# A change to a kernel

A Trainium2 kernel in raw Bass. Each change is traced through the code before it is run; then its result is given, and at the end why.

## The inputs

From the reference program:

~~~python
D_MODEL = 1024
BATCH = 1
SEQ = 1024
DEPTH = 1
D_MIX = D_MODEL
CONV_WIDTH = D_MIX // 2
CONV_K = 3
RWKV_WIDTH = D_MIX - CONV_WIDTH
RWKV_HEAD = 64
RWKV_HEADS = RWKV_WIDTH // RWKV_HEAD
LORA_DECAY = 64
LORA_ICLR = 64
LORA_GATE = 128
RWKV_COLS = 3 * RWKV_WIDTH + LORA_DECAY + LORA_ICLR + LORA_GATE
IN_COLS = 3 * CONV_WIDTH + RWKV_COLS
N_EXPERTS = 32
TOP_K = 4
D_FF = D_MODEL
SWIGLU_LIMIT = 7.0
SWIGLU_ALPHA = 1.702
EXPERT_BLOCK = 128
RMS_EPS = 1e-5
GN_EPS = 64e-5
kernel_name = "hybrid_shortconv_rwkv7_moe_block"
_drawn_inputs = setup_inputs
def setup_inputs(seed: int = 0) -> dict:
    key = jax.random.key(seed)
    ks = jax.random.split(key, 26)
    f32 = jnp.float32
    L, D, H, N = DEPTH, D_MODEL, RWKV_HEADS, RWKV_HEAD
    def nrm(k, shape, scale):
        return jax.random.normal(k, shape, f32) * scale
    return {
        "x": nrm(ks[0], (BATCH, SEQ, D), 1.0),
        "norm_mix_w": 1.0 + nrm(ks[1], (L, D), 0.02),
        "w_in": nrm(ks[2], (L, D, IN_COLS), D ** -0.5),
        "conv_w": nrm(ks[3], (L, CONV_K, CONV_WIDTH), CONV_K ** -0.5),
        "mu_shift": jax.random.uniform(ks[4], (L, RWKV_COLS), f32, 0.0, 1.0),
        "w0": jax.random.uniform(ks[5], (L, RWKV_WIDTH), f32, -6.0, 1.0),
        "w_decay_up": nrm(ks[6], (L, LORA_DECAY, RWKV_WIDTH), 0.1),
        "a0": nrm(ks[7], (L, RWKV_WIDTH), 0.3),
        "w_iclr_up": nrm(ks[8], (L, LORA_ICLR, RWKV_WIDTH), 0.1),
        "w_gate_up": nrm(ks[9], (L, LORA_GATE, RWKV_WIDTH), LORA_GATE ** -0.5),
        "k_k": 0.85 + nrm(ks[10], (L, RWKV_WIDTH), 0.05),
        "k_a": 1.0 + nrm(ks[11], (L, RWKV_WIDTH), 0.05),
        "r_k": nrm(ks[12], (L, H, N), 0.1),
        "ln_x_w": 1.0 + nrm(ks[13], (L, RWKV_WIDTH), 0.02),
        "ln_x_b": nrm(ks[14], (L, RWKV_WIDTH), 0.02),
        "w_out": nrm(ks[15], (L, D_MIX, D), D_MIX ** -0.5),
        "norm_ffn_w": 1.0 + nrm(ks[16], (L, D), 0.02),
        "router_w": nrm(ks[17], (L, D, N_EXPERTS), D ** -0.5),
        "router_b": nrm(ks[18], (L, N_EXPERTS), 0.01),
        "gu_w": nrm(ks[19], (L, N_EXPERTS, D, 2 * D_FF), D ** -0.5),
        "gu_b": nrm(ks[20], (L, N_EXPERTS, 2 * D_FF), 0.01),
        "dn_w": nrm(ks[21], (L, N_EXPERTS, D_FF, D), D_FF ** -0.5),
        "dn_b": nrm(ks[22], (L, N_EXPERTS, D), 0.01),
        "norm_final_w": 1.0 + nrm(ks[23], (D,), 0.02),
    }
def setup_inputs(seed=0):
    import zlib
    import numpy as np
    out = dict(_drawn_inputs(seed))
    spreads = {}
    factors = {'ln_x_b': 3.048, 'gu_b': 8.0, 'dn_b': 8.0, 'norm_final_w': 2.907}
    for name, (base, spread) in spreads.items():
        noise = np.random.default_rng([zlib.crc32(name.encode()), seed]).standard_normal(out[name].shape)
        drawn = base * np.exp(spread * noise) if base else spread * noise
        out[name] = __import__('jax').numpy.asarray(drawn.astype(out[name].dtype))
    for name, factor in factors.items():
        out[name] = (out[name] * factor).astype(out[name].dtype)
    return out
~~~

## The kernel

This version passes the check below. Parts that the changes do not touch are left out, as marked.

~~~python
import concourse.bass as bass
from concourse import mybir
from contextlib import ExitStack
import math
import numpy as np
FP = mybir.dt.float32
I32 = mybir.dt.int32
ALU = mybir.AluOpType
ACT = mybir.ActivationFunctionType
AX = mybir.AxisListType
P = 128
T = 1024
D = 1024
KT = D // P
TT = T // P
HALF = 512
# ... lines 17 to 23 left out
E = 32
TOPK = 4
F = 1024
C = 160
REST = C - P
SIZES = [P, 144, C]
PIECES = P // REST
PW = D // PIECES
ENTRY = 2 + 2 * PIECES
ROUNDS = -(-T // C)
LIST = ROUNDS * C
# ... lines 35 to 42 left out
NWM = 54
# ... lines 44 to 75 left out
class Chain:
    def __init__(self, eng, sem, base=0):
        self.eng, self.sem, self.base, self.n = eng, sem, base, 0
    def link(self, ins):
        self.n += 1
        ins.then_inc(self.sem, 1)
        self.eng.wait_ge(self.sem, self.base + self.n)
def build(nc, x, w_in_t, prm_d, lora_d, wgate_d, normw_d, w_out, router_w, router_b, gub_d, gu_w, dn_w,
          dn_b, consts_d, list0_d, entry_d, out, conv_d, bonus_d, xn_d, acc_d, list_d):
    ctx = ExitStack()
    with ctx:
        def sem(name):
            return ctx.enter_context(nc.semaphore(name))
        def sb(name, shape, dt=FP):
            return ctx.enter_context(nc.sbuf_tensor(name, shape, dt))
        arena = sb("arena", [P, 196 * 256])
        def at(kb, *shape):
            n = math.prod(shape)
            o = int(kb * 256)
            v = arena[:, o:o + n]
            if len(shape) == 2:
                v = v.rearrange("p (a b) -> p a b", b=shape[1])
            elif len(shape) == 3:
                v = v.rearrange("p (a b c) -> p a b c", b=shape[1], c=shape[2])
            elif len(shape) == 4:
                v = v.rearrange("p (a b c d) -> p a b c d", b=shape[1], c=shape[2], d=shape[3])
            return v
        ps = ctx.enter_context(nc.psum_tensor("ps", [P, 8, HALF], FP))
        cst = sb("cst", [P, K_MIX])
        prm = sb("prm_sb", [P, NPRM])
        omka = sb("omka", [P, RT])
        stat = sb("stat", [P, 3, TT])
        cL = sb("cL", [P, RT, NCH])
        ident = cst[:, K_ID:K_ID + P]
        ones2 = cst[:, K_ONES2:K_ONES2 + P]
        xs = at(0, TT, D)
        sqj = at(32, D)
# ... lines 113 to 118 left out
        xnT = at(96, KT, T)
        win = at(128, 3, KT * P)
# ... lines 121 to 142 left out
        centre = sb("centre", [P, P])
        woA, woB = at(80, RT, D), at(176, RT, D)
        h_sb = at(96, TT, D)
        xres = [at(64 + 4 * s, D) for s in range(2)]
        sqj2 = at(72, D)
        xn2 = [at(76, D), at(172, D)]
# ... lines 149 to 165 stand in the diff
        spare = sb("spare", [P, 1])
        gsum = sb("gsum", [P, TT])
        slot_f = sb("slot_f", [P, TOPK])
        slot_i = sb("slot_i", [P, TT, TOPK], I32)
        entry = sb("entry", [P, TT, TOPK, ENTRY], I32)
# ... lines 171 to 177 stand in the diff
        xg = at(48, D)
        xg2 = at(52, PW)
        xT = at(136, KT, C)
        actT = at(144, KT, C)
        dnb, dnb2 = at(152, D), at(156, PW)
        Yt = at(160, D)
        Y2 = at(164, PW)
        gub = at(168, E * 2 * KT)
        gub1 = at(170, E * 2 * KT)
        gt, lt, sgm = ([at(172 + 2 * k + s, C) for s in range(2)] for k in range(3))
        idx_g = sb("idx_g", [P, 2], I32)
        idx_g2 = sb("idx_g2", [P, 2], I32)
        idx_s = sb("idx_s", [P, 2], I32)
        idx_s2 = sb("idx_s2", [P, 2], I32)
        hf = at(0, TT, D)
        fin = at(32, TT, D)
        nw3 = at(186, D)
        sqj3 = at(68, D)
# ... lines 196 to 245 left out
        s_xz, s_sz = sem("xg_zero"), sem("sizes_ready")
# ... lines 247 to 258 left out
        s_hot, s_rank, s_rku, s_slot = sem("experts_chosen"), sem("ranks"), sem("ranks_used"), sem("slots")
# ... lines 260 to 262 left out
        s_wt = [sem(f"expert_w{u}") for u in range(6)]
        s_ig, s_gx, s_is, s_sc = (sem("gather_list_in"), sem("tokens_gathered"), sem("scatter_list_in"),
                                  sem("rows_scattered"))
        s_xt, s_xe, s_gu, s_gd, s_g1, s_gs, s_act = (sem("xT"), sem("xT_copied"), sem("gu"), sem("gu_read"), sem("glu"),
                                                     sem("glu_sigmoid"), sem("act_ready"))
        s_dn, s_db, s_yr, s_ye, s_l1 = sem("dn"), sem("dn_bias_in"), sem("y_rows"), sem("dn_read"), sem("lin")
        s_md = sem("experts_done")
# ... lines 270 to 277 stand in the diff
        def iclr_products(i):
            return 8 * i + 2 if i else 2
        def norm_products(i):
            return 8 * i + 4
        def bonus_products(i):
            return 8 * i + 8 if i < RT - 1 else 8 * i + 6
        def weights_of(e, u):
            src = gu_w if u < 4 else dn_w
            o = u * HALF if u < 4 else (u - 4) * HALF
            return src[bass.ds(e, 1), :, o:o + HALF].rearrange("a (k p) n -> p (a k) n", p=P)
        def rounds(eng, body):
            body(0)
            eng.wait_ge(s_flag, 1)
            with eng.Fori(1, ROUNDS) as r:
                need = eng.value_load(flags[0:1, bass.ds(r, 1)], min_val=0, max_val=1)
                with eng.If(need > 0):
# ... lines 294 to 298 left out
        def _(sp):
# ... lines 300 to 313 left out
            with sp.Fori(1, RT) as i:
                for j in range(3):
                    sp.wait_ge(s_pcv, 6 * i + 2 * j - 4)
                    sp.dma_start(win[:, (NR + j) % 3, :],
                                 w_in_t[bass.ds(NR + 3 * i + j, 1)].rearrange("a p n -> (a p) n")
                                 ).then_inc(s_wcv[j], 16)
            sp.wait_ge(s_z, 2)
            def stage_bkv(c, s):
                sp.dma_start(BKc[s], BK[:, :, bass.ds(c, 1), :, :].rearrange("p r c k t -> p (r c) k t")
                             ).then_inc(s_st[s], 16)
                sp.dma_start(Vc[s], V[:, :, bass.ds(c * L, L)]).then_inc(s_st[s], 16)
            def stage_ar(c, s):
                sp.dma_start(ARc[s], AR[:, :, bass.ds(c, 1), :, :].rearrange("p r c k t -> p (r c) k t")
# ... lines 327 to 336 left out
            with sp.Fori(0, NCH // 2 - 1) as it:
# ... lines 338 to 353 left out
            for u in range(3):
                sp.dma_start(wslot[u], weights_of(0, u)).then_inc(s_wt[u], 16)
# ... lines 356 to 370 left out
            def bias_in(e):
                row = dn_b[e:e + 1, :] if isinstance(e, int) else dn_b[bass.ds(e, 1), :]
                sp.dma_start(dnb, row.to_broadcast([P, D])).then_inc(s_db, 16)
                for g in range(PIECES):
                    sp.dma_start(dnb2[g * REST:(g + 1) * REST, :],
                                 row[:, g * PW:(g + 1) * PW].to_broadcast([REST, PW])).then_inc(s_db, 16)
            sp.wait_ge(s_lg, TT)
            sp.dma_start(gub, gub_d).then_inc(s_mi, 16)
            bias_in(0)
            sp.dma_start(nw3, normw_d[1]).then_inc(s_fi, 16)
# ... lines 381 to 386 stand in the diff
                with sp.Fori(lo, E) as e:
                    for u in range(6):
                        n = r * E + e
                        if u < 4:
                            sp.wait_ge(s_gu, 8 * n + 2 * u - 6)
# ... lines 392 to 398 stand in the diff
            for g in range(GROUPS):
                lo, hi = g * GROUP, (g + 1) * GROUP
                sp.dma_start(hf[:, lo:hi, :], acc_d[lo * P:hi * P, :].rearrange("(t p) n -> p t n", p=P)
                             ).then_inc(s_x[g], 16)
            for t in range(TT):
                sp.wait_ge(s_o, t + 1)
                sp.dma_start(out[t * P:(t + 1) * P, :], fin[:, t, :]).then_inc(s_out[t % 2], 16)
            for k in range(2):
                sp.wait_ge(s_out[k], 16 * TT // 2)
        @block.gpsimd
# ... lines 409 to 415 stand in the diff
                pool.dma_start(bonus_d[i], bonus_st[:, i % 2, :]).then_inc(s_bo[i % 2], 16)
                if i == 0:
                    pool.dma_start(list_d, list0_d).then_inc(s_l0, 16)
            for k in range(2):
                pool.wait_ge(s_bo[k], 16 * RT // 2)
            with pool.Fori(0, RT) as i:
                pool.wait_ge(s_cd, 2 * i + 3)
                pool.dma_start(conv_d[bass.ds(i, 1)].rearrange("a p n -> (a p) n"), conv_st[:, 0, :]).then_inc(s_cvo, 16)
                pool.wait_ge(s_cvo, 16 * i + 16)
                pool.sem_inc(s_cvr, 1)
            pool.wait_ge(s_z, 2)
            bd1 = cst[:, K_M1T:K_M1T + L].unsqueeze(1).to_broadcast([P, RT, L])
            i2 = cst[:, K_ID2:K_ID2 + L].unsqueeze(1).to_broadcast([P, RT, L])
            with pool.Fori(0, NCH // 2) as it:
                for s in range(2):
# ... lines 431 to 433 left out
                    nc.gpsimd.tensor_tensor(TTst[s], TTst[s], i2, ALU.add).then_inc(s_tt0[s], 1)
# ... lines 435 to 446 left out
            for t in range(TT):
                pool.wait_ge(s_slot, t + 1)
                for k in range(TOPK):
                    pool.indirect_dma_start(list_d, bass.IndirectOffsetOnAxis(ap=slot_i[:, t, k:k + 1], axis=0),
                                            entry[:, t, k, :], None).then_inc(s_ls, 16)
            pool.wait_ge(s_ls, 16 * TT * TOPK)
# ... lines 453 to 455 left out
            def list_in(e, r, big, little, sem_in):
                o = e * LIST + r * C
                pool.dma_start(big[:, :], list_d[bass.ds(o, P), 0:2]).then_inc(sem_in, 16)
                pool.dma_start(little[:, :], list_d[bass.ds(o + P, REST), 2:ENTRY].rearrange("j (g c) -> g j c", c=2)
                               ).then_inc(sem_in, 16)
            def gather(e, r, m):
                pool.wait_ge(s_gx, 32 * m)
                pool.sem_inc(s_pool_apart, 1)
# ... lines 464 to 466 left out
                pool.sem_inc(s_pool_apart, 1)
                pool.indirect_dma_start(xg, None, xn_d, bass.IndirectOffsetOnAxis(ap=idx_g[:, 0:1], axis=0),
                                        bounds_check=T - 1, oob_is_err=False).then_inc(s_gx, 16)
                pool.indirect_dma_start(xg2, None, xn_pieces, bass.IndirectOffsetOnAxis(ap=idx_g2[:, 0:1], axis=0),
                                        bounds_check=PIECES * T - 1, oob_is_err=False).then_inc(s_gx, 16)
            def rows_out(e, r, free):
                n = r * E + e
                gather(e + 1, r, r * (E + 1) + e + 1)
                if not free:
                    pool.wait_ge(s_sc, 32 * n)
                    pool.sem_inc(s_scr, 1)
                list_in(e, r, idx_s, idx_s2, s_is)
                pool.wait_ge(s_is, 32 * n + 32)
                pool.wait_ge(s_yr, 3 * n + 3)
                pool.sem_inc(s_pool_apart, 1)
                pool.indirect_dma_start(acc_d, bass.IndirectOffsetOnAxis(ap=idx_s[:, 0:1], axis=0), Yt, None,
                                        compute_op=ALU.add).then_inc(s_sc, 16)
                pool.indirect_dma_start(acc_pieces, bass.IndirectOffsetOnAxis(ap=idx_s2[:, 0:1], axis=0), Y2, None,
                                        compute_op=ALU.add).then_inc(s_sc, 16)
            def expert_rows(r):
                gather(0, r, r * (E + 1))
                if isinstance(r, int):
                    pool.wait_ge(s_ai, 16 * TT)
                    rows_out(0, r, True)
                    with pool.Fori(1, E) as e:
                        rows_out(e, r, False)
                else:
                    with pool.Fori(0, E) as e:
# ... lines 495 to 498 left out
            pool.sem_inc(s_md, 1)
        @block.scalar
        def _(act):
# ... lines 502 to 504 left out
            def evacuate_act(t):
                act.wait_ge(s_tr, 2 * t + 1)
                for k in range(4):
                    last = nc.scalar.activation(xnT[:, k, t * P:(t + 1) * P],
                                                ps[:, 4 + 2 * (t % 2), k * P:(k + 1) * P], ACT.Copy,
                                                scale=prm[:, NWM + k:NWM + k + 1])
# ... lines 511 to 535 left out
            def norm_root(i):
                for h in range(2):
                    act.wait_ge(s_pm, norm_products(i) + h + 1)
                    nc.scalar.activation(W8[:, h * HALF:(h + 1) * HALF], ps[:, 6 + h, :], ACT.Sqrt).then_inc(s_nr, 1)
            for i in range(RT):
# ... lines 541 to 556 left out
                nc.scalar.activation(W3, W2, ACT.Exp, scale=-KAPPA).then_inc(s_ex, 1)
                nc.scalar.activation(W1, W1, ACT.Exp, scale=-KAPPA).then_inc(s_ex, 1)
                act.wait_ge(s_ex, 3 * i + 1)
                nc.scalar.activation(W2, W2, ACT.Exp, scale=KAPPA).then_inc(s_ex, 1)
# ... lines 561 to 566 left out
            with act.Fori(0, RT) as i:
                for h in range(2):
# ... lines 569 to 573 left out
                    nc.scalar.copy(ccs[:, h * HALF:(h + 1) * HALF], ps[:, ring_pair(NR) + h, :]).then_inc(s_ccp, 1)
            lo, hi = slice(0, N), slice(N, P)
            act.wait_ge(s_z, 2)
            with act.Fori(0, NCH // 2) as it:
# ... lines 578 to 605 left out
                for s in range(2):
# ... lines 607 to 610 left out
                    nc.scalar.copy(YF[:, :, bass.ds((2 * it + s) * L, L)],
                                   ps[:, 4 * s + 1, 0:RT * L].rearrange("p (r i) -> p r i", i=L)).then_inc(s_yc[s], 1)
            def square(i):
                for h in range(2):
                    act.wait_ge(s_cn, 2 * i + h + 1)
                    nc.scalar.activation(gn_sq[i % 2][:, h * HALF:(h + 1) * HALF], ps[:, 2 * (i % 2) + h, :],
                                         ACT.Square).then_inc(s_ysq, 1)
            square(0)
            for i in range(RT):
# ... lines 620 to 625 left out
                for h in range(2):
                    act.wait_ge(s_vp, 2 * i + h + 1)
                    nc.scalar.activation(gn_sd[i % 2][:, h * HALF:(h + 1) * HALF], ps[:, 4 + h, :], ACT.Ln,
                                         bias=gneps[:, :], scale=1.0 / N).then_inc(s_va, 1)
                act.wait_ge(s_va, 2 * i + 2)
                nc.scalar.activation(gn_sd[i % 2], gn_sd[i % 2], ACT.Exp, scale=-0.5).then_inc(s_sd, 1)
            for t in range(TT + 2):
# ... lines 633 to 638 left out
                if t >= 2:
                    u = t - 2
                    act.wait_ge(s_ex2, u + 1)
                    nc.scalar.activation(gates[:, u, :], gates[:, u, :], ACT.Exp, accum_out=gsum[:, u:u + 1]
# ... lines 643 to 652 left out
            gate, gate2 = idx_s[:, 1:2].bitcast(FP), idx_s2[:, 1:2].bitcast(FP)
            def copy_xT(m):
                for q in range(2):
                    act.wait_ge(s_xt, 3 * m + q + 1)
                    nc.scalar.copy(xT[:, 4 * q:4 * q + 4, 0:P], ps[:, 4 + q, :].rearrange("p (k c) -> p k c", c=P)
                                   ).then_inc(s_xe, 1)
                act.wait_ge(s_xt, 3 * m + 3)
                nc.scalar.copy(xT.rearrange("p (g k) c -> p k g c", k=2)[:, :, :, P:C],
                               ps[:, 7, 0:2 * P].rearrange("p (k g j) -> p k g j", k=2, g=PIECES)).then_inc(s_xe, 1)
            def expert_act(r):
                copy_xT(r * (E + 1))
                with act.Fori(0, E) as e:
                    n = r * E + e
                    for f in range(KT):
                        act.wait_ge(s_g1, 8 * n + f + 1)
# ... lines 668 to 679 stand in the diff
                    act.wait_ge(s_x[g], 32)
                    act.wait_ge(s_sq2, TT + t)
                    nc.scalar.activation(sqj3, hf[:, t, :], ACT.Square, accum_out=stat3[:, 0, t:t + 1]
                                         ).then_inc(s_sq2, 1)
                act.wait_ge(s_ms2, TT + g + 1)
                w = slice(g * GROUP, (g + 1) * GROUP)
                nc.scalar.activation(stat3[:, 1, w], stat3[:, 1, w], ACT.Sqrt).then_inc(s_rt2, 1)
        @block.vector
        def _(dve):
            ch = Chain(dve, s_dv)
            nwm = prm[:, NWM:NWM + KT]
            def evacuate_dve(t):
# ... lines 692 to 694 left out
                nc.vector.tensor_tensor(xnT[:, k:KT, t * P:(t + 1) * P], src[:, k:KT, :],
                                        nwm[:, k:KT].unsqueeze(2).to_broadcast([P, KT - k, P]), ALU.mult
                                        ).then_inc(s_tv, 1)
            dve.wait_ge(s_par, 2 * 16)
            for g in range(4):
                w = slice(2 * g, 2 * g + 2)
                dve.wait_ge(s_sq, 2 * g + 2)
                nc.vector.tensor_scalar(stat[:, 1, w], stat[:, 0, w], 1.0 / D, RMS_EPS, ALU.mult, ALU.add
                                        ).then_inc(s_ms, 1)
                dve.wait_ge(s_rt, g + 1)
                ch.link(nc.vector.reciprocal(stat[:, 2, w], stat[:, 1, w]))
# ... lines 706 to 715 left out
            ch.link(nc.vector.tensor_scalar(omka[:, :], prm[:, KAW:KAW + RT], -1.0, 1.0, ALU.mult, ALU.add))
            def shift(n, dst, wait=None):
# ... lines 718 to 721 left out
                ch.link(nc.vector.tensor_tensor(W6, past, now, ALU.subtract))
                mu = {0: 12, 1: 13}.get(n, (n - 2) % 3 * RT + (n - 2) // 3)
                nc.vector.scalar_tensor_tensor(out=dst, in0=W6, scalar=prm[:, MU + mu:MU + mu + 1], in1=now,
                                               op0=ALU.mult, op1=ALU.add).then_inc(s_pu, 1)
# ... lines 726 to 728 left out
            def bonus_product(i):
# ... lines 730 to 732 left out
                nc.vector.tensor_tensor(bonus_st[:, i % 2, 0:HALF], ps[:, 6, :], V[:, i, 0:HALF], ALU.mult)
                nc.vector.tensor_tensor(bonus_st[:, i % 2, HALF:T], ps[:, 7, :], V[:, i, HALF:T],
                                        ALU.mult).then_inc(s_bu, 1)
            for i in range(RT):
# ... lines 737 to 739 left out
                for c in range(NCH):
                    w = slice(c * L, (c + 1) * L)
                    last = nc.vector.tensor_tensor_scan(W2[:, w], W1[:, w], W1[:, w], 0.0, ALU.add, ALU.max)
                ch.link(last)
                nc.vector.tensor_tensor(W1, W2, W1, ALU.subtract).then_inc(s_cu, 1)
# ... lines 745 to 753 left out
                ch.link(nc.vector.tensor_scalar(W6, W4, prm[:, KAW + i:KAW + i + 1], omka[:, i:i + 1], ALU.mult, ALU.add))
                ch.link(nc.vector.tensor_tensor(q_k, q_k, W6, ALU.mult))
                dve.wait_ge(s_ex, 3 * i + 3)
                cv = [a.rearrange("p (c t) -> p c t", t=L) for a in (W4, q_k, W2, W1, W7)]
                lo, hi = slice(0, N), slice(N, P)
# ... lines 759 to 762 left out
                ch.link(nc.vector.tensor_scalar(W8, W8, 1e-12, None, ALU.max))
                ch.link(nc.vector.reciprocal(W8, W8))
                ch.link(nc.vector.tensor_tensor(W7, W7, W8, ALU.mult))
                ch.link(nc.vector.tensor_tensor(W4, W4, W7, ALU.mult))
# ... lines 767 to 774 left out
            with dve.Fori(0, RT) as i:
# ... lines 776 to 788 left out
                for h in range(2):
                    dve.wait_ge(s_pcv, 6 * i + 4 + h + 1)
                    dve.wait_ge(s_cvr, i + 1)
                    nc.vector.tensor_tensor(conv_st[:, 0, h * HALF:(h + 1) * HALF], t_cv[:, h * HALF:(h + 1) * HALF],
                                            ps[:, ring_pair(NR + 2) + h, :], ALU.mult).then_inc(s_cd, 1)
            dve.wait_ge(s_cd, 2 * RT + 1)
            dve.sem_inc(s_z, 2)
            lo, hi = slice(0, N), slice(N, P)
            nc.vector.memset(gneps[:, :], GN_EPS)
            nc.vector.scalar_tensor_tensor(out=centre[:, :], in0=ones2, scalar=-1.0 / N, in1=ident,
                                           op0=ALU.mult, op1=ALU.add).then_inc(s_ctr, 1)
            nc.vector.memset(St[0], 0.0).then_inc(s_zv, 1)
            dve.wait_ge(s_zv, 1)
            mg = cst[:, K_MG:K_MG + P].unsqueeze(1).to_broadcast([P, RT, P])
            m1 = cst[:, K_M1:K_M1 + L].unsqueeze(1).to_broadcast([P, RT, L])
            i2 = cst[:, K_ID2:K_ID2 + L].unsqueeze(1).to_broadcast([P, RT, L])
            with dve.Fori(0, NCH // 2) as it:
                cc = Chain(dve, s_cst, it * 2)
                for s in range(2):
# ... lines 808 to 811 left out
                    decay = cL[:, :, bass.ds(2 * it + s, 1)].unsqueeze(3).to_broadcast([P, RT, 1, 2 * L])
                    def scale_bk():
                        nc.vector.tensor_tensor(BKs[s].rearrange("p r k t -> p r (k t)").unsqueeze(2),
                                                BKc[s].rearrange("p r k t -> p r (k t)").unsqueeze(2),
# ... lines 816 to 826 left out
                    cc.link(nc.vector.tensor_tensor(Tst[s], MAt[s][:, 0], m1, ALU.mult))
                    nc.vector.tensor_tensor(Tst[s], Tst[s], i2, ALU.add).then_inc(s_t[s], 1)
                for l in range(len(LEVELS)):
                    me = cst[:, K_ME + l * L:K_ME + (l + 1) * L].unsqueeze(1).to_broadcast([P, RT, L])
# ... lines 831 to 835 left out
                    for s in range(2):
                        b = 4 * s
                        if l < 4:
                            dve.wait_ge(s_pe_f[s], 4 * it + l + 1)
                            dve.wait_ge(s_t[s], 5 * it + l + 1)
                            nc.vector.tensor_tensor(Tst[s], ps[:, b + 2, 0:RT * L].rearrange("p (r i) -> p r i", i=L),
                                                    Tst[s], ALU.add).then_inc(s_t[s], 1)
# ... lines 843 to 847 left out
                        nc.vector.tensor_tensor(TTst[s], ps[:, b + 1, 0:RT * L].rearrange("p (r i) -> p r i", i=L),
                                                TTst[s], ALU.add).then_inc(s_tt[s], 1)
                for s in range(2):
# ... lines 851 to 855 left out
                    decay = cL[:, :, bass.ds(2 * it + s, 1)].to_broadcast([P, RT, L])
# ... lines 857 to 867 left out
                    nc.vector.tensor_tensor(St[1 - s], ps[:, b + 3, 0:RT * L].rearrange("p (r i) -> p r i", i=L),
                                            Sc, ALU.add).then_inc(s_s[s], 1)
            dve.wait_ge(s_pi, 16 * (RT + 2))
            for i in range(RT):
                y = mixT[:, RT + i, :]
                dve.wait_ge(s_sd, i + 1)
                for h in range(2):
                    w = slice(h * HALF, (h + 1) * HALF)
# ... lines 876 to 879 left out
                dve.wait_ge(s_nm, i + 1)
                ch.link(nc.vector.scalar_tensor_tensor(out=y, in0=y, scalar=prm[:, LNB + i:LNB + i + 1],
                                                       in1=bonus_in[:, i, :], op0=ALU.add, op1=ALU.add))
                dve.wait_ge(s_gp, 2 * i + 2)
# ... lines 884 to 891 stand in the diff
                dve.wait_ge(s_op, 2 * t + 2)
                b = 2 * (t % 2)
                nc.vector.tensor_tensor(h_sb[:, t, 0:HALF], ps[:, b, :], xres[t % 2][:, 0:HALF], ALU.add)
                nc.vector.tensor_tensor(h_sb[:, t, HALF:D], ps[:, b + 1, :], xres[t % 2][:, HALF:D],
                                        ALU.add).then_inc(s_h, 1)
            def list_slots(u):
                one_hot = hot4[u % 2]
                dve.wait_ge(s_g4, u + 1)
                ch.link(nc.vector.reciprocal(gsum[:, u:u + 1], gsum[:, u:u + 1]))
                ch.link(nc.vector.tensor_scalar(gates[:, u, :], gates[:, u, :], gsum[:, u:u + 1], None, ALU.mult))
                nc.vector.tensor_copy(entry[:, u, :, :].rearrange("p k (c two) -> p k c two", two=2)[:, :, :, 1].bitcast(FP),
                                      gates[:, u, :].unsqueeze(2).to_broadcast([P, TOPK, PIECES + 1]))
# ... lines 904 to 910 stand in the diff
            for t in range(TT + 2):
                if t < TT:
                    residual(t)
                if t >= 2:
                    list_slots(t - 2)
                if t < TT:
                    dve.wait_ge(s_sq2, t + 1)
                    nc.vector.tensor_scalar(stat2[:, 1, t:t + 1], stat2[:, 0, t:t + 1], 1.0 / D, RMS_EPS,
                                            ALU.mult, ALU.add).then_inc(s_ms2, 1)
                    dve.wait_ge(s_rt2, t + 1)
                    ch.link(nc.vector.reciprocal(stat2[:, 2, t:t + 1], stat2[:, 1, t:t + 1]))
# ... lines 922 to 927 left out
                                                   in1=nw2, op0=ALU.mult, op1=ALU.mult).then_inc(s_xn2, 1)
                if 1 <= t <= TT:
                    u = t - 1
                    one_hot, chosen = hot4[u % 2], hots[u % 2]
# ... lines 932 to 961 stand in the diff
                with dve.Fori(0, E) as e:
                    n = r * E + e
                    for f in range(KT):
                        b = f % 2
                        dve.wait_ge(s_gu, 8 * n + f + 1)
                        nc.vector.tensor_scalar(gt[b], ps[:, b, 0:C], gub[:, bass.ds(e * 16 + 2 * f, 1)], LIMIT,
# ... lines 968 to 974 stand in the diff
                        dve.wait_ge(s_l1, 8 * n + f + 1)
# ... lines 976 to 987 stand in the diff
                w = slice(g * GROUP, (g + 1) * GROUP)
                dve.wait_ge(s_sq2, TT + (g + 1) * GROUP)
                nc.vector.tensor_scalar(stat3[:, 1, w], stat3[:, 0, w], 1.0 / D, RMS_EPS, ALU.mult, ALU.add
                                        ).then_inc(s_ms2, 1)
                dve.wait_ge(s_rt2, TT + g + 1)
                ch.link(nc.vector.reciprocal(stat3[:, 2, w], stat3[:, 1, w]))
# ... lines 994 to 997 left out
        def _(pe):
            for _ in range(CODE_SHIFT):
                pe.sem_inc(s_pe_apart, 1)
            def project(slot, bank, h):
                for kt in range(KT):
                    last = nc.tensor.matmul(ps[:, bank + h, :], win[:, slot, kt * P:(kt + 1) * P],
                                            xnT[:, kt, h * HALF:(h + 1) * HALF], start=kt == 0, stop=kt == KT - 1)
# ... lines 1005 to 1013 left out
            def bonus(i):
# ... lines 1015 to 1019 left out
                for h in range(2):
                    nc.tensor.matmul(ps[:, 6 + h, :], ones2, W8[:, h * HALF:(h + 1) * HALF],
# ... lines 1022 to 1049 left out
            def norm(i):
                pe.wait_ge(s_sk, i + 1)
                for h in range(2):
                    pe.wait_ge(s_sg, 4 * i + 2 + h + 1)
                    nc.tensor.matmul(ps[:, 6 + h, :], ones2, W8[:, h * HALF:(h + 1) * HALF],
                                     start=True, stop=True).then_inc(s_pm, 1)
            for i in range(RT):
# ... lines 1057 to 1059 left out
                for h in range(2):
                    if i:
                        pe.wait_ge(s_nr, 2 * i + h - 1)
                    nc.tensor.matmul(ps[:, 6 + h, :], lora[0:LORA, i * P:(i + 1) * P],
                                     tdwa[0:LORA, h * HALF:(h + 1) * HALF], start=True, stop=True).then_inc(s_pm, 1)
# ... lines 1065 to 1067 left out
                for h in range(2):
                    pe.wait_ge(s_sg, 4 * i + h + 1)
                    nc.tensor.matmul(ps[:, 6 + h, :], lora[LORA:P, i * P:(i + 1) * P],
                                     tdwa[LORA:P, h * HALF:(h + 1) * HALF], start=True, stop=True).then_inc(s_pm, 1)
# ... lines 1072 to 1096 left out
            with pe.Fori(0, NCH // 2) as it:
# ... lines 1098 to 1120 left out
                for l in range(len(LEVELS)):
                    for s in range(2):
                        b = 4 * s
                        if l == 0:
                            pe.wait_ge(s_bs, 2 * it + s + 1)
                            pe.wait_ge(s_ac, 2 * it + s + 1)
                            pe.sem_inc(s_pe_apart, 1)
# ... lines 1128 to 1137 left out
                        pe.sem_inc(s_pe_apart, 1)
# ... lines 1139 to 1142 left out
                    if l == 0:
                        for s in range(2):
                            b = 4 * s
                            pe.wait_ge(s_bc[s], 2 * it + 2)
                            pe.sem_inc(s_pe_apart, 1)
# ... lines 1148 to 1151 left out
                    for s in range(2):
# ... lines 1153 to 1158 left out
                        pe.sem_inc(s_pe_apart, 1)
# ... lines 1160 to 1168 left out
                for s in range(2):
# ... lines 1170 to 1172 left out
                    pe.sem_inc(s_pe_apart, 1)
# ... lines 1174 to 1180 left out
                for s in range(2):
# ... lines 1182 to 1188 left out
                    pe.sem_inc(s_pe_apart, 1)
# ... lines 1190 to 1211 left out
            def centred(i):
                if i >= 2:
                    pe.wait_ge(s_nm, i - 1)
                for h in range(2):
                    nc.tensor.matmul(ps[:, 2 * (i % 2) + h, :], centre[:, :], YF[:, i, h * HALF:(h + 1) * HALF],
# ... lines 1217 to 1219 left out
            def variance(i):
                for h in range(2):
# ... lines 1222 to 1224 left out
                    nc.tensor.matmul(ps[:, 4 + h, :], ones2, gn_sq[i % 2][:, h * HALF:(h + 1) * HALF],
                                     start=True, stop=True).then_inc(s_vp, 1)
            def gate_of(i):
                if i:
                    pe.wait_ge(s_mix, i)
                for h in range(2):
                    nc.tensor.matmul(ps[:, 6 + h, :], wgate[:, i * P:(i + 1) * P], sdg[:, h * HALF:(h + 1) * HALF],
# ... lines 1232 to 1241 left out
            def out_project(t, h):
                if t >= 2:
                    pe.wait_ge(s_h, t - 1)
                for k in range(2 * RT):
                    wo = (woA, woB)[k // RT]
                    last = nc.tensor.matmul(ps[:, 2 * (t % 2) + h, :], mixT[:, k, t * P:(t + 1) * P],
                                            wo[:, k % RT, h * HALF:(h + 1) * HALF], start=k == 0,
                                            stop=k == 2 * RT - 1)
                last.then_inc(s_op, 1)
            for t in range(TT + 2):
# ... lines 1252 to 1266 left out
                if 0 <= u < TT:
# ... lines 1268 to 1272 left out
                    for kt in range(KT):
                        last = nc.tensor.matmul(ps[:, 6, 0:E], xn2T[u % 2][:, kt, :], rw[:, kt, :],
                                                start=kt == 0, stop=kt == KT - 1)
                    last.then_inc(s_lg, 1)
                if t >= 2:
                    u = t - 2
                    pe.wait_ge(s_hot, u + 1)
                    if u:
                        pe.wait_ge(s_rku, u)
# ... lines 1282 to 1294 stand in the diff
                                pe.wait_ge(s_xe, 3 * m + (2 if kt == 0 and size == P else 3))
                            o = f % 2 * 2 * P + k
                            last = nc.tensor.matmul(ps[:, f % 2, k * C:k * C + size],
                                                    wslot[u][:, kt, o:o + 2 * P - 1:2], xT[:, kt, 0:size],
                                                    start=kt == 0, stop=kt == KT - 1, skip_group_check=f == KT - 1)
                    if f < KT - 1:
                        last.then_inc(s_gu, 1)
            def gate_up_end():
                for kt in range(KT - SHARED, KT):
                    last = nc.tensor.matmul(ps[:, 1, C:2 * C], wslot[3][:, kt, 2 * P + 1:4 * P:2], xT[:, kt, :],
                                            start=False, stop=kt == KT - 1, skip_group_check=True)
# ... lines 1306 to 1320 stand in the diff
                                                wslot[4 + g // 2][:, ft, g % 2 * PW:(g % 2 + 1) * PW],
                                                start=ft == 0, stop=ft == KT - 1, skip_group_check=True)
                last.then_inc(s_dn, 1)
            def transpose_tokens(m):
                pe.wait_ge(s_gx, 32 * m + 32)
                for kt in range(KT):
                    last = nc.tensor.transpose(ps[:, 4 + kt // 4, kt % 4 * P:(kt % 4 + 1) * P], xg[:, kt * P:(kt + 1) * P],
                                               ident)
                    if kt % 4 == 3:
                        last.then_inc(s_xt, 1)
                for k in range(2):
# ... lines 1332 to 1360 stand in the diff
IN_TILES = ([3072, 3200] + [1536 + k * 512 + i * P for i in range(4) for k in range(3)]
            + [[512, 1024, 0][k] + i * P for i in range(4) for k in range(3)])
def kernel(**a):
    import concourse.bacc as _bacc
# ... lines 1365 to 1375 left out
    w_in_t = np.stack([w_in[:, o:o + P].reshape(KT, P, P).transpose(1, 0, 2).reshape(P, KT * P) for o in IN_TILES])
    rep = lambda v: np.ascontiguousarray(np.broadcast_to(v, (P, v.shape[-1])))
    arrays = {
# ... lines 1379 to 1387 left out
        "gub": np.ascontiguousarray(a["gu_b"][0].reshape(E, KT, P, 2).transpose(2, 0, 1, 3).reshape(P, E * 2 * KT)),
# ... lines 1389 to 1392 left out
        "list0": entries(T + np.arange((E + 1) * LIST) % LIST % C),
        "entry0": np.repeat(entries(np.arange(TT)[None, :] * P + np.arange(P)[:, None])[:, :, None, :], TOPK, axis=2),
# ... lines 1395 to 1398 left out
    out = nc.dram_tensor("out", (T, D), FP, kind="ExternalOutput").ap()
    scratch = [("conv_s", (RT, P, T), FP), ("bonus_s", (RT, P, T), FP), ("xn_s", (T, D), FP),
               ("sum_s", (T + TRASH, D), FP), ("list_s", ((E + 1) * LIST, ENTRY), I32)]
# ... lines 1402 to 1405 left out
    return r.results[0]["out"].reshape(1, T, D)
~~~

## The check

Each version is built for the chip and then run in the instruction-level simulator with its race detector on. The run must end, and the outputs must be finite and agree with the reference within bounds. A version can fail by a data race, a semaphore race, a deadlock, NaN or inf, wrong values, a read of memory that it has not written, or a refusal by the build. The simulator fills memory that was never written with NaN and refuses most reads of bytes that still belong to an earlier tile.

## Change 1, to the kernel above

~~~diff
--- before.py
+++ after.py
@@ -149,17 +149,18 @@
         xn2T = [at(160 + 4 * s, KT, P) for s in range(2)]
         nw2 = at(168, D)
         rw = at(192, KT, E)
-        lg, hot, prod, rk = (at(193 + n * 0.125, E) for n in range(4))
+        lg, rk = at(193, E), at(193.125, E)
         hots = [at(193.5 + s * 0.125, E) for s in range(2)]
         prod4 = at(195, TOPK, E)
         hot4 = [at(194 + s * 0.5, TOPK, E) for s in range(2)]
         rb = at(193.875, E)
         cst2 = sb("cst2", [P, NCONST - K_MIX])
         tri, ones, iexp = (cst2[:, a - K_MIX:b - K_MIX] for a, b in ((K_TRI, K_ALL), (K_ALL, K_EXP), (K_EXP, NCONST)))
-        desc = sb("desc", [P, E])
         eoff = sb("eoff", [P, E])
         seen = sb("seen", [P, E])
-        topv = sb("topv", [P, TT, TOPK])
+        topv = sb("topv", [P, TT, 8])
+        topi = sb("topi", [P, 8], mybir.dt.uint32)
+        topf = sb("topf", [P, TOPK])
         gates = sb("gates", [P, TT, TOPK])
         small = sb("small", [P, 8])
         gneps = sb("gneps", [P, 1])
@@ -171,7 +172,7 @@
         flags = sb("flags", [P, 8], I32)
         size_f = at(194, ROUNDS, E)
         left = at(193.75, E)
-        size_i = sb("size_i", [P, ROUNDS * E], I32)
+        size_i = sb("size_i", [P, ROUNDS, E + 1], I32)
         stat2 = sb("stat2", [P, 3, TT])
         stat3 = sb("stat3", [P, 3, TT])
         wslot = [at(o, KT, HALF) for o in (0, 16, 32, 64, 80, 96)]
@@ -270,8 +271,8 @@
         s_fi, s_o, s_out = sem("final_inputs"), sem("out_ready"), two("written")
         s_ai = sem("sums_written")
         CODE_SHIFT = 32
-        MOE_SHIFT = 6
-        SHARED = 4
+        MOE_SHIFT = 29
+        SHARED = 6
         NR = 2 + 3 * RT
         def decay_products(i):
             return 8 * i - 2 if i else 0
@@ -381,6 +382,7 @@
             sp.wait_ge(s_xw[0], 16 * TT // 2)
             sp.wait_ge(s_xw[1], 16 * TT // 2)
             sp.wait_ge(s_ai, 16 * TT)
+            sp.wait_ge(s_gx, 32)
             for u in (3, 4, 5):
                 sp.dma_start(wslot[u], weights_of(0, u)).then_inc(s_wt[u], 16)
             def expert_weights(lo, r):
@@ -392,7 +394,7 @@
                         else:
                             sp.wait_ge(s_dn, 3 * n)
                         sp.dma_start(wslot[u], weights_of(e, u)).then_inc(s_wt[u], 16)
-                    sp.wait_ge(s_ye, 3 * n + 3)
+                    sp.wait_ge(s_ye, 3 * n + 6)
                     bias_in(e)
             rounds(sp, lambda r: expert_weights(1 if isinstance(r, int) else 0, r))
             sp.wait_ge(s_md, 1)
@@ -409,7 +411,8 @@
         def _(pool):
             for ahead in (*s_y, *s_yc, *s_s, s_ccp, s_u, s_cd, s_cvr, s_scr):
                 pool.sem_inc(ahead, 1)
-            pool.sem_inc(s_ye, 3)
+            for ahead, by in ((s_ye, 6), (s_xe, 3), (s_gd, KT), (s_act, KT)):
+                pool.sem_inc(ahead, by)
             nc.gpsimd.memset(praw[:, :, 0:1], 0.0).then_inc(s_pz, 1)
             for i in range(RT):
                 pool.wait_ge(s_bu, i + 1)
@@ -668,12 +671,12 @@
                         nc.scalar.activation(sgm[f % 2], gt[f % 2], ACT.Sigmoid, scale=ALPHA).then_inc(s_gs, 1)
                     copy_xT(r * (E + 1) + e + 1)
                     act.wait_ge(s_is, 32 * n + 32)
-                    for h in range(2):
-                        act.wait_ge(s_ye, 3 * n + 4 + h)
-                        nc.scalar.activation(Yt[:, h * HALF:(h + 1) * HALF], Yt[:, h * HALF:(h + 1) * HALF], ACT.Copy,
-                                             scale=gate).then_inc(s_yr, 1)
-                    act.wait_ge(s_ye, 3 * n + 6)
+                    act.wait_ge(s_ye, 3 * n + 7)
+                    nc.scalar.activation(Yt[:, 0:HALF], Yt[:, 0:HALF], ACT.Copy, scale=gate).then_inc(s_yr, 1)
+                    act.wait_ge(s_ye, 3 * n + 8)
                     nc.scalar.activation(Y2, Y2, ACT.Copy, scale=gate2).then_inc(s_yr, 1)
+                    act.wait_ge(s_ye, 3 * n + 9)
+                    nc.scalar.activation(Yt[:, HALF:D], Yt[:, HALF:D], ACT.Copy, scale=gate).then_inc(s_yr, 1)
             rounds(act, expert_act)
             for g in range(GROUPS):
                 for t in range(g * GROUP, (g + 1) * GROUP):
@@ -884,8 +887,8 @@
                 nc.vector.tensor_tensor(y[:, 0:HALF], y[:, 0:HALF], ps[:, 6, :], ALU.mult)
                 nc.vector.tensor_tensor(y[:, HALF:T], y[:, HALF:T], ps[:, 7, :], ALU.mult).then_inc(s_mix, 1)
             dve.wait_ge(s_wo, 16 * (RT + 4))
-            ch.link(nc.vector.memset(seen[:, :], 0.0))
-            ch.link(nc.vector.tensor_scalar(desc[:, :], iexp, -1.0, float(E), ALU.mult, ALU.add))
+            nc.vector.memset(size_i[:, :, 0:1], 0)
+            nc.vector.tensor_scalar(seen[:, :], iexp, float(LIST), None, ALU.mult)
             ch.link(nc.vector.tensor_scalar(eoff[:, :], iexp, float(LIST), None, ALU.mult))
             def residual(t):
                 dve.wait_ge(s_xr[t % 2], 16 * (t // 2 + 1))
@@ -904,7 +907,6 @@
                 dve.wait_ge(s_rank, u + 1)
                 ch.link(nc.vector.tensor_tensor(rk, ps[:, 7, 0:E], seen[:, :], ALU.add))
                 nc.vector.tensor_tensor(seen[:, :], ps[:, 7, E:2 * E], seen[:, :], ALU.add).then_inc(s_rku, 1)
-                ch.link(nc.vector.tensor_tensor(rk, rk, eoff[:, :], ALU.add))
                 ch.link(nc.vector.tensor_tensor(prod4, one_hot, rk.unsqueeze(1).to_broadcast([P, TOPK, E]), ALU.mult))
                 ch.link(nc.vector.reduce_sum(slot_f[:, :], prod4, AX.X))
                 nc.vector.tensor_copy(slot_i[:, u, :], slot_f[:, :]).then_inc(s_slot, 1)
@@ -932,30 +934,25 @@
                     dve.wait_ge(s_lg, u + 1)
                     nc.vector.tensor_tensor(lg, ps[:, 6, 0:E], rb, ALU.add).then_inc(s_lgu, 1)
                     dve.wait_ge(s_lgu, u + 1)
-                    for k in range(TOPK):
-                        ch.link(nc.vector.reduce_max(topv[:, u, k:k + 1], lg, AX.X))
-                        ch.link(nc.vector.scalar_tensor_tensor(out=hot, in0=lg, scalar=topv[:, u, k:k + 1],
-                                                               in1=desc[:, :], op0=ALU.is_equal, op1=ALU.mult))
-                        ch.link(nc.vector.reduce_max(small[:, 0:1], hot, AX.X))
-                        ch.link(nc.vector.tensor_scalar(one_hot[:, k, :], desc[:, :], small[:, 0:1], None, ALU.is_equal))
-                        if k < TOPK - 1:
-                            ch.link(nc.vector.scalar_tensor_tensor(out=lg, in0=one_hot[:, k, :], scalar=-3e38, in1=lg,
-                                                                   op0=ALU.mult, op1=ALU.add))
-                    nc.vector.tensor_scalar(gates[:, u, :], topv[:, u, :], topv[:, u, 0:1], None, ALU.subtract
+                    ch.link(nc.vector.max(topv[:, u, :], lg))
+                    ch.link(nc.vector.max_index(topi[:, :], topv[:, u, :], lg))
+                    ch.link(nc.vector.tensor_copy(topf[:, :], topi[:, 0:TOPK]))
+                    ch.link(nc.vector.tensor_tensor(one_hot, iexp.unsqueeze(1).to_broadcast([P, TOPK, E]),
+                                                    topf[:, :].unsqueeze(2).to_broadcast([P, TOPK, E]), ALU.is_equal))
+                    nc.vector.reduce_sum(chosen, one_hot.rearrange("p k e -> p e k"), AX.X).then_inc(s_hot, 1)
+                    nc.vector.tensor_scalar(gates[:, u, :], topv[:, u, 0:TOPK], topv[:, u, 0:1], None, ALU.subtract
                                             ).then_inc(s_ex2, 1)
-                    ch.link(nc.vector.tensor_tensor(chosen, one_hot[:, 0, :], one_hot[:, 1, :], ALU.add))
-                    ch.link(nc.vector.tensor_tensor(prod, one_hot[:, 2, :], one_hot[:, 3, :], ALU.add))
-                    nc.vector.tensor_tensor(chosen, chosen, prod, ALU.add).then_inc(s_hot, 1)
+            ch.link(nc.vector.tensor_tensor(seen[:, :], seen[:, :], eoff[:, :], ALU.subtract))
             ch.link(nc.vector.reduce_max(small[:, 1:2], seen[:, :], AX.X))
             nc.vector.tensor_scalar(flags[:, :], iexp[:, 0:8], float(C), small[:, 1:2], ALU.mult, ALU.is_lt
                                     ).then_inc(s_flag, 1)
             for r in range(ROUNDS):
                 ch.link(nc.vector.tensor_scalar(left, seen[:, :], float(-r * C), None, ALU.add))
-                ch.link(nc.vector.tensor_scalar(size_f[:, r, :], left, float(SIZES[0]), None, ALU.is_gt))
+                ch.link(nc.vector.tensor_scalar(size_f[:, r, :], left, float(SIZES[0]), 1.0, ALU.is_gt, ALU.add))
                 for z in SIZES[1:-1]:
                     ch.link(nc.vector.scalar_tensor_tensor(out=size_f[:, r, :], in0=left, scalar=float(z),
                                                            in1=size_f[:, r, :], op0=ALU.is_gt, op1=ALU.add))
-            nc.vector.tensor_copy(size_i[:, :], size_f.rearrange("p r e -> p (r e)")).then_inc(s_sz, 1)
+            nc.vector.tensor_copy(size_i[:, :, 1:E + 1], size_f).then_inc(s_sz, 1)
             dve.wait_ge(s_mi, 4 * 16)
             ch.link(nc.vector.tensor_scalar(gub1, gub, 1.0, None, ALU.add))
             def expert_dve(r):
@@ -968,7 +965,7 @@
                                                 ALU.add, ALU.min).then_inc(s_g1, 1)
                         nc.vector.tensor_scalar(lt[b], ps[:, b, C:2 * C], gub1[:, bass.ds(e * 16 + 2 * f + 1, 1)],
                                                 LIMIT + 1, ALU.add, ALU.min).then_inc(s_gd, 1)
-                        dve.wait_ge(s_gd, 8 * n + f + 1)
+                        dve.wait_ge(s_gd, 8 * n + KT + f + 1)
                         dve.wait_ge(s_gs, 8 * n + f + 1)
                         nc.vector.scalar_tensor_tensor(out=lt[b], in0=lt[b], scalar=1 - LIMIT, in1=sgm[b],
                                                        op0=ALU.max, op1=ALU.mult).then_inc(s_l1, 1)
@@ -976,12 +973,12 @@
                         nc.vector.tensor_tensor(actT[:, f, :], lt[b], gt[b], ALU.mult).then_inc(s_act, 1)
                     dve.wait_ge(s_scr, n + 1)
                     dve.wait_ge(s_db, 16 * (PIECES + 1) * (n + 1))
-                    for h in range(2):
-                        w = slice(h * HALF, (h + 1) * HALF)
-                        dve.wait_ge(s_dn, 3 * n + h + 1)
-                        nc.vector.tensor_tensor(Yt[:, w], ps[:, 2 + h, :], dnb[:, w], ALU.add).then_inc(s_ye, 1)
+                    dve.wait_ge(s_dn, 3 * n + 1)
+                    nc.vector.tensor_tensor(Yt[:, 0:HALF], ps[:, 2, :], dnb[:, 0:HALF], ALU.add).then_inc(s_ye, 1)
+                    dve.wait_ge(s_dn, 3 * n + 2)
+                    nc.vector.tensor_tensor(Y2, ps[:, 6, 0:PW], dnb2, ALU.add).then_inc(s_ye, 1)
                     dve.wait_ge(s_dn, 3 * n + 3)
-                    nc.vector.tensor_tensor(Y2, ps[:, 6, 0:PW], dnb2, ALU.add).then_inc(s_ye, 1)
+                    nc.vector.tensor_tensor(Yt[:, HALF:D], ps[:, 3, :], dnb[:, HALF:D], ALU.add).then_inc(s_ye, 1)
             rounds(dve, expert_dve)
             dve.wait_ge(s_fi, 16)
             for g in range(GROUPS):
@@ -1282,13 +1279,13 @@
                     nc.tensor.matmul(ps[:, 7, 0:E], tri, hots[u % 2], start=True, stop=True)
                     nc.tensor.matmul(ps[:, 7, E:2 * E], ones, hots[u % 2], start=True, stop=True).then_inc(s_rank, 1)
             pe.wait_ge(s_rku, TT)
-            def gate_up(n, m, size):
-                for f in range(KT):
+            def gate_up(n, m, size, columns):
+                for f in columns:
                     u = f // 2
                     if f % 2 == 0:
                         pe.wait_ge(s_wt[u], 16 * n + 16)
                     if f >= 2:
-                        pe.wait_ge(s_gd, 8 * n + f - 1)
+                        pe.wait_ge(s_gd, 8 * n + KT + f - 1)
                     for k in range(2):
                         for kt in range(KT - SHARED if f == KT - 1 and k else KT):
                             if f == 0 and k == 0 and kt in (0, 4):
@@ -1306,15 +1303,16 @@
                 last.then_inc(s_gu, 1)
             def down_half(n, h):
                 pe.wait_ge(s_wt[4 + h], 16 * n + 16)
-                pe.wait_ge(s_ye, 3 * n + 1 + h)
+                pe.wait_ge(s_ye, 3 * n + 4 + 2 * h)
                 for ft in range(KT):
                     if h == 0 and ft in (0, KT - 1):
-                        pe.wait_ge(s_act, 8 * n + (KT if ft else KT - 1))
+                        pe.wait_ge(s_act, 8 * n + KT + (KT if ft else KT - 1))
                     last = nc.tensor.matmul(ps[:, 2 + h, :], actT[:, ft, 0:P], wslot[4 + h][:, ft, :],
                                             start=ft == 0, stop=ft == KT - 1)
                 last.then_inc(s_dn, 1)
             def down_rest(n):
-                pe.wait_ge(s_ye, 3 * n + 3)
+                pe.wait_ge(s_wt[5], 16 * n + 16)
+                pe.wait_ge(s_ye, 3 * n + 5)
                 for ft in range(KT):
                     for g in range(PIECES):
                         last = nc.tensor.matmul(ps[g * REST:(g + 1) * REST, 6, 0:PW], actT[:, ft, P:C],
@@ -1332,29 +1330,28 @@
                     last = nc.tensor.transpose(ps[:, 7, k * P:(k + 1) * P], xg2[:, k * P:(k + 1) * P], ident)
                 last.then_inc(s_xt, 1)
             def expert_pe(r):
-                pe.wait_ge(s_sz, 1)
-                transpose_tokens(r * (E + 1))
-                with pe.Fori(0, E) as e:
-                    n, m = r * E + e, r * (E + 1) + e
-                    need = pe.value_load(size_i[0:1, bass.ds(n, 1)], min_val=0, max_val=len(SIZES) - 1)
+                with pe.Fori(0, E + 1) as turn:
+                    n, m = r * E + turn - 1, r * (E + 1) + turn
+                    need = pe.value_load(size_i[0:1, r, bass.ds(turn, 1)] if isinstance(r, int) else
+                                         size_i[0:1, bass.ds(r, 1), bass.ds(turn, 1)], min_val=0, max_val=len(SIZES))
+                    for z in reversed(range(len(SIZES))):
+                        for columns in (range(0, KT // 2), range(KT // 2, KT)):
+                            with pe.If(need == z + 1):
+                                gate_up(n, m, SIZES[z], columns)
                     with pe.If(need > 0):
-                        with pe.If(need > 1):
-                            gate_up(n, m, SIZES[2])
-                        with pe.Else():
-                            gate_up(n, m, SIZES[1])
-                    with pe.Else():
-                        gate_up(n, m, SIZES[0])
-                    gate_up_end()
-                    down_half(n, 0)
-                    transpose_tokens(m + 1)
-                    down_half(n, 1)
-                    with pe.If(need > 0):
+                        gate_up_end()
+                        down_half(n, 0)
+                    transpose_tokens(m)
+                    with pe.If(need > 1):
                         down_rest(n)
-                    with pe.Else():
-                        pe.wait_ge(s_ye, 3 * n + 3)
+                    with pe.If(need == 1):
+                        pe.wait_ge(s_ye, 3 * n + 5)
                         nc.tensor.matmul(ps[0:REST, 6, 0:REST], actT[:, 0, P:C], ident[:, 0:REST], start=True, stop=True
                                          ).then_inc(s_dn, 1)
-                pe.wait_ge(s_xe, 3 * (r + 1) * (E + 1))
+                    with pe.If(need > 0):
+                        down_half(n, 1)
+                    pe.wait_ge(s_sz, 1)
+                pe.wait_ge(s_xe, 3 * (r + 1) * (E + 1) + 3)
             for _ in range(MOE_SHIFT):
                 pe.sem_inc(s_pe_apart, 1)
             rounds(pe, expert_pe)
~~~

### Trace

1. Hunks in order.
- Buffers: `hot`, `prod`, `desc` go; `topv` becomes [P, 8, 8]; `topi` (uint32) and `topf` are new; `size_i` becomes [P, 7, 33].
- Constants: `MOE_SHIFT` 29, `SHARED` 6.
- SP: new `wait_ge(s_gx, 32)` before expert 0's slots 3 to 5; the bias wait becomes `3 * n + 6`.
- Pool: head starts of 6 on `s_ye`, 3 on `s_xe`, KT on `s_gd` and `s_act`.
- ACT: scales Yt low, Y2, Yt high in that order.
- DVE setup: `size_i` column 0 zeroed, `seen` seeded with `LIST * iexp`; the `rk + eoff` add is removed.
- DVE top-k: `max` and `max_index`; sizes now 1 to 3.
- DVE expert: `s_gd` wait offset by KT; Y2 before Yt high.
- PE: loop of E + 1 turns, `gate_up` split by columns, down order half 0, rest, half 1.

2. Buffers. `lg` (193) keeps its old address; `rk` moves to 193.125, where `hot` was. `size_f` is 896 bytes from 194, over `hot4`, which only DVE reads or writes in the printed lines; `left` at 193.75 lies between `hots[1]` and `rb`. SBUF growth is 128 + 32 + 16 + 28 - 128 = 76 bytes; the full total cannot be formed, so no sum.

3. Top-k. Is every new operand written first? `lg` is awaited through `s_lgu`; `max` writes eight values of `topv[:, u, :]` and is linked; `max_index` writes `topi`, linked; `topf` is a linked fp32 conversion of the first four. `one_hot` compares `iexp` with `topf`, both broadcast to [P, 4, 32], linked. `flags` uses `iexp[:, 0:8]` times C against the maximum count, and `eoff` uses it times LIST, so it counts 0 to 31 and matches the index. Values come in descending order, so slot k of `topv` pairs with slot k of `topi`. All operands are SBUF.

4. `chosen` is the sum over k through "p k e -> p e k". At t = 4, u = 3, it rewrites `hots[1]`, last read by PE's rank for u = 1. In the same trip `list_slots(2)` waits `s_rank` 3, so rank 1 is complete. `hot4[1]` was last read by `list_slots(1)` in trip 3, by a linked instruction. The gates subtraction comes after `s_hot`, but it only reads linked `topv` and signals `s_ex2` itself. No hole here.

5. Ranks. `seen` begins at 1120e, `rk = ps + seen` gives 1120e + rank, and the one-hot sum picks it: the old slot exactly. Values stay under 36,000, exact in fp32. Is `seen` complete before the final subtraction? Its last update is followed by two linked instructions in `list_slots(7)`, and the Trainium skill's PSUM page calls the VectorE queue strict FIFO, so their completion covers it. Subtracting `eoff` returns plain counts for `flags` and `left`.

6. Sizes. Count 100 gives 0 + 1 = 1; 130 gives 2; 150 gives 1 + 1 + 1 = 3. The loop over `SIZES[1:-1]` is only 144, so 3 is the maximum and matches `max_val=len(SIZES)`. `need == z + 1` maps to 128, 144, 160.

7. First read of `size_i`. Turn 0 reads `[0, r, 0]` before any `s_sz` wait; who wrote it? The memset does, ahead of linked instructions on DVE, and PE has passed `s_rku` TT, whose increments come from later DVE work. The later copy writes columns 1 to 32, so round 0's element 0 is not touched by it. Turn 0 ends with `wait_ge(s_sz, 1)`, so turn 1's load of column 1 follows the copy. Rounds 1 and up start after that wait.

8. PE trips, r = 0. Turn 0: n = -1, m = 0, need 0; every If skips, `transpose_tokens(0)` waits `s_gx` 32. Turn 1: n = 0, m = 1; `gate_up` waits `s_xe` 5 or 6, which is the head start 3 plus the copies of m = 0. Turn 17: n = 16, m = 17, wait up to 54 = 3 + 51, the 17 sets m = 0 to 16. Turn 32: n = 31, m = 32, then transposes the extra gather of list E. The final wait is 3 * 33 + 3 = 102 = 3 + 99. At n = -1 the shifted values stay non-negative: `-8 + KT + 1` is 1, `16n + 16` is 0.

9. Can a transpose overwrite banks 4, 5, 7 while ACT still copies? On every turn with need above 0, `gate_up` waits `3m + 3` at kt = 4 at the latest, before the transposes. On turn 0 of a later round the closing wait of the previous round covers it. The first one needs DVE done with bank 7, which `s_rku` TT closes. Conversely xT is overwritten only after `s_xt` of transposes issued behind `gate_up_end`; the skill's TensorE page has matmuls complete in program order.

10. `s_gd` and `s_act`. `gate_up` at f = 2, n = 0 waits 9: 8 plus column 0's read. DVE's own wait 8n + 8 + f + 1 counts its own increment. `down_half(n, 0)` waits 8n + 15 at ft = 0 and 8n + 16 at ft = 7: all eight act columns. Bank 0 and 1 reuse at the next expert is covered by that 16.

11. `s_ye` and `s_dn`. Before expert n DVE stands at 3n + 6. Half 0 waits 3n + 4 (the previous Yt low read), rest and the dummy matmul 3n + 5 (Y2), half 1 waits 3n + 6. PE raises `s_dn` half 0, rest, half 1; DVE reads bank 2 at 3n + 1, bank 6 at 3n + 2, bank 3 at 3n + 3. ACT waits 3n + 7, 8, 9 for low, Y2, high in DVE's order. SP's bias reload waits 3n + 6, all three reads of the previous expert. Consistent throughout.

12. Weights. `down_rest` now precedes half 1 and reads slots 4 and 5: slot 4 was awaited by half 0, slot 5 by the added `pe.wait_ge(s_wt[5], 16 * n + 16)`. With need 1 the dummy reads no weight. SP reloads slots 4 and 5 after `s_dn` 3n, all three signals; the order among them does not matter.

13. `SHARED = 6`: column 7's second half runs kt 0 and 1, `gate_up_end` runs kt 2 to 7. With size 128, columns 128 to 159 miss two terms. The kt = 0 start cleared the bank's bits, so kt 2 overwrites there and the rest add: finite values in rows that hold no token. The 128 real columns get all eight terms.

14. Deadlock by SP's `s_gx` wait? Gather 0 needs the lists, the normalised rows and a fresh `xg`; SP has already waited `s_xw` and `s_ai`, and the printed part of the gather needs nothing SP issues later. Pool: `gather(1)` then wants turn 0's transposes, which need only gather 0. ACT's order (sigmoids, copy m, scaling) matches PE's (gate up, half 0, transposes, rest, half 1). No cycle appears.

15. Could the head starts meet a wait wrongly? Pool issues them before its first other work, and gather 0, which starts the expert phase, comes from Pool later. Lines 464-466, where the gather presumably waits on an unseen semaphore, are left out; a wait there on `s_xe` would shift, but nothing printed shows that.

16. Weighing. No fault found. The riskiest access is turn 0's unguarded `value_load` of `size_i[0, 0, 0]`, closed by the memset and PE's `s_rku` TT wait. What remains is builder acceptance of the three-index load and of equality in `If`. The forecast is a pass.

Verdict before the run: it passes the check (chance of passing: 80 in 100).

### Result

The version passed the check.

## Why change 1 passed

A near version failed with a data race:

~~~text
RaceCondition: Single-core race (core 0)
READ(arena) without proper synchronization with prior op WRITE(arena) that updates expert_w5 to 16, but this READ only waited on expert_w5 >= 0. The prior op is SDMA packets on HWDGE queue of SP (qSPDynamicHW) engines 0,1,2,3,4,5,6,7,8,9,10,11,12,13,14,15 (#133 on engine 0).
Prior Instruction I-283 :  SP DMACopy out=[dt.float32@arena_set+24576:[[50176, 128], [512, 8], [1, 512]]] in=[dt.float32@dn_w_set+512:[[1024, 128], [131072, 8], [1, 512]]] queue=qSPDynamicHW mode=Copy oob_is_err=True cce_op=AluOpType.bypass single_packet=False ant_dge_precooked=True  update:S[expert_w5]+=16
[cut]
~~~

From that version to this one:

~~~diff
--- before.py
+++ after.py
@@ -272,6 +272,6 @@
         s_ai = sem("sums_written")
         CODE_SHIFT = 32
-        MOE_SHIFT = 6
-        SHARED = 4
+        MOE_SHIFT = 29
+        SHARED = 6
         NR = 2 + 3 * RT
         def decay_products(i):
@@ -1312,4 +1312,5 @@
                 last.then_inc(s_dn, 1)
             def down_rest(n):
+                pe.wait_ge(s_wt[5], 16 * n + 16)
                 pe.wait_ge(s_ye, 3 * n + 5)
                 for ft in range(KT):
~~~

The easiest place to break was the new order in `expert_pe`: `down_rest(n)` now runs before `down_half(n, 1)`. Its matmuls read `wslot[4 + g // 2]`, so g = 2 and 3 read `wslot[5]`. In the passing kernel before the change, `down_half(n, 1)` came first, and its `pe.wait_ge(s_wt[4 + h], 16 * n + 16)` with h = 1 covered that read. After the reorder only slot 4 is awaited by half 0. The added `pe.wait_ge(s_wt[5], 16 * n + 16)` restores the cover.

The near version lacks that line. Its message names the DMA that raises `expert_w5` to 16 and writes the arena at element 24576, which is 96 * 256, the start of `wslot[5]`; the source offset 512 is `HALF`, so this is expert 0's second half of `dn_w`. The read had waited only for `expert_w5 >= 0`. The reading instruction is cut off; likely it is a `down_rest(0)` matmul. `MOE_SHIFT` and `SHARED` differ too, but neither adds a wait on `s_wt[5]`.

The deciding rule is in the message: a read of DMA-written bytes must be ordered after that DMA's completion, which here PE's wait on its semaphore `s_wt[5]` gives. The DMA page agrees: only the full 16 means all data has landed.

The trace in hindsight. Step 12 decided it: slot 5 is read by the rest before half 1, and the added `s_wt[5]` wait covers it; the near run confirms that this line is needed. Recounted: the `s_xe` waits 5 or 6, 54 and 102, the `s_gd` wait 9 and the growth of 76 bytes all hold. Step 16 ranked the `size_i` load as riskiest, while the near fault lay at step 12's place. Steps 14 and 15 lean on the left-out gather lines. The pass settles, for this simulator run, the doubts over the three-index load, equality in `If` and the head starts; it settles nothing about the chip, which was not run.

To carry over. When a block of matmuls moves ahead of another on the tensor queue, list every weight slot it reads and check that a wait on each slot's DMA semaphore still comes before it, since the wait may have belonged to the block it overtook.
